# A change to a kernel

A Trainium2 kernel in Tile. Each change is traced through the code before it is run; then its result is given, and at the end why.

## The inputs

From the reference program:

~~~python
D_MODEL = 1024
BATCH = 1
SEQ = 256
DEPTH = 2
N_MIXERS = 2
N_RG_LAYERS = (DEPTH + 1) // 2
N_NSA_LAYERS = DEPTH // 2
RMS_EPS = 1e-6
D_FF = 4 * D_MODEL
D_RNN = D_MODEL
RG_BLOCKS = 4
RG_BLOCK_W = D_RNN // RG_BLOCKS
CONV_W = 4
RG_C = 8.0
N_HEADS = 16
HEAD_DIM = D_MODEL // N_HEADS
N_KV_GROUPS = 4
HEADS_PER_GROUP = N_HEADS // N_KV_GROUPS
CMP_LEN = 32
CMP_STRIDE = 16
CMP_RATIO = CMP_LEN // CMP_STRIDE
SLC_LEN = 64
N_SELECT = 16
WINDOW = 512
Q_BLOCK = 128
Q_COLS = N_HEADS * HEAD_DIM
KV_COLS = N_KV_GROUPS * HEAD_DIM
GATE_COLS = 3 * N_HEADS
NSA_IN_COLS = Q_COLS + 6 * KV_COLS + GATE_COLS
ALIBI_MAX = 8.0
NEG_INF = -1e30
FORCE_BONUS = 1e4
kernel_name = 'hybrid_rglru_nsa_trunk'
~~~

The reference program's inputs, by name, type and shape:

~~~text
x: float32 [1, 256, 1024]
norm_mix: float32 [2, 1024]
norm_ffn: float32 [2, 1024]
norm_final: float32 [1024]
rg_w_in: float32 [1, 1024, 2048]
rg_conv_w: float32 [1, 4, 1024]
rg_conv_b: float32 [1, 1024]
rg_w_a: float32 [1, 4, 256, 256]
rg_b_a: float32 [1, 1024]
rg_w_x: float32 [1, 4, 256, 256]
rg_b_x: float32 [1, 1024]
rg_lambda: float32 [1, 1024]
rg_w_out: float32 [1, 1024, 1024]
nsa_w_in: float32 [1, 1024, 2608]
nsa_b_gate: float32 [1, 48]
nsa_pe_k: float32 [1, 32, 64]
nsa_pe_v: float32 [1, 32, 64]
nsa_w1_k: float32 [1, 2048, 64]
nsa_w2_k: float32 [1, 64, 64]
nsa_w1_v: float32 [1, 2048, 64]
nsa_w2_v: float32 [1, 64, 64]
nsa_w_out: float32 [1, 1024, 1024]
mlp_w_up: float32 [2, 1024, 4096]
mlp_w_down: float32 [2, 4096, 1024]
~~~

## The kernel

This version passes the check below. Parts that the changes do not touch are left out, as marked.

~~~python
from contextlib import ExitStack
import numpy as np
import concourse.bass as bass
import concourse.tile as tile
from concourse import mybir
from concourse._compat import with_exitstack
F32 = mybir.dt.float32
F32R = mybir.dt.float32r
AF = mybir.ActivationFunctionType
OP = mybir.AluOpType
AX = mybir.AxisListType
PSUM = bass.MemoryType.PSUM
P = 128
S = 256
D = 1024
KC = D // P
NF = 32
NH = 16
NEG = -1e30
EPS = 1e-6
NVCOL = 560
NB = 15
NCP = 16
V_GM, V_GF, V_GL = 0, 16, 32
V_CW, V_CB, V_BA, V_BX, V_LAM = 40, 72, 80, 88, 96
V_PEK, V_PEV, V_BG = 104, 120, 136
V_N = 184
C_ID, C_D0, C_D1, C_DC, C_MC, C_BM, C_QS, C_SL = 0, 128, 256, 512, 544, 576, 584, 592
C_N = 608
# ... lines 30 to 46 left out
def mlp_pieces(i):
    return [("up%d" % i, m) for m in range(NF)] + [("dn%d" % i, m * 4 + j) for m in range(8) for j in range(4)]
def piece_cols(name):
    return 2 * NVCOL if name == "v" else 1024
@with_exitstack
def trunk_kernel(ctx: ExitStack, tc: tile.TileContext, x_in, vec_in, const_in, w2_in, wts, out):
# ... lines 53 to 55 left out
    consts = ctx.enter_context(tc.tile_pool(name="consts", bufs=1))
    xpool = ctx.enter_context(tc.tile_pool(name="xres", bufs=1))
    hpool = ctx.enter_context(tc.tile_pool(name="hsplit", bufs=1))
    raw = ctx.enter_context(tc.tile_pool(name="raw", bufs=5))
    wsp = ctx.enter_context(tc.tile_pool(name="wsplit", bufs=7))
    spool = ctx.enter_context(tc.tile_pool(name="stats", bufs=1))
# ... lines 62 to 65 left out
    WMAX = 2 * NVCOL
    def issue(parts=1):
        i = state["dma"]
        if i >= len(order):
            return
        n = piece_cols(order[i][0])
        t = raw.tile([P, WMAX], F32, name="raw", tag="raw")
        src = wts[offs[i]:offs[i + 1]].rearrange("(p n) -> p n", p=P)
        for a in range(0, n, n // parts):
            nc.sync.dma_start(t[:, a:a + n // parts], src[:, a:a + n // parts])
        raws[i] = t
        state["dma"] += 1
    def split_hi(eng=None):
# ... lines 79 to 84 left out
        hi = wsp.tile([P, WMAX], F32R, name="whi", tag="whi")
        lo = wsp.tile([P, WMAX], F32R, name="wlo", tag="wlo")
# ... lines 87 to 91 left out
        state["split"] += 1
    def split_lo(eng=None):
        i = state["lo"]
        if i >= state["split"]:
            return
        n = piece_cols(order[i][0])
        hi, lo = ready[i]
        (eng or dve).tensor_tensor(lo[:, :n], raws.pop(i)[:, :n], hi[:, :n].bitcast(F32), op=OP.subtract)
        state["lo"] += 1
    deferred = []
    def later(fn):
        deferred.append(fn)
    def flush():
        todo, deferred[:] = deferred[:], []
        for fn in todo:
            fn()
    def tick(lo=None, hi=None):
        split_lo(lo)
        flush()
        split_hi(hi)
    def get(name, idx):
        i = state["get"]
        assert order[i] == (name, idx), (order[i], name, idx)
        state["get"] += 1
        assert state["lo"] > i
        return ready.pop(i)
    def mm3(ps, wh, wl, xh, xl, start, stop):
        pe.matmul(ps, wh, xh, start=start, stop=False)
        pe.matmul(ps, wh, xl, start=False, stop=False)
        pe.matmul(ps, wl, xh, start=False, stop=stop)
    vec = consts.tile([P, V_N], F32, name="vec")
    xt = xpool.tile([P, KC, S], F32, name="xt")
    nc.scalar.dma_start(vec, vec_in)
    nc.sync.dma_start(xt[:, 0:2], x_in[:, 0:2])
    issue(2)
    for k in (2, 4, 6):
        nc.scalar.dma_start(xt[:, k:k + 2], x_in[:, k:k + 2])
    for _ in range(3):
        issue()
    cst = consts.tile([P, C_N], F32, name="cst")
    w2raw = consts.tile([64, 192], F32, name="w2raw")
    ones = consts.tile([P, P], F32, name="ones")
    pool.memset(ones, 1.0)
    epst = consts.tile([P, 1], F32, name="epst")
    pool.memset(epst, EPS)
    hh = hpool.tile([P, KC, S], F32R, name="hh")
    hl = hpool.tile([P, KC, S], F32R, name="hl")
    acc = spool.tile([P, S], F32, name="acc")
    rstd = spool.tile([P, S + 2], F32, name="rstd")
    def chunk_stats(m):
        if m == 0:
            pool.tensor_tensor(acc, xt[:, 0], xt[:, 0], op=OP.mult)
        else:
            sq = spool.tile([P, S], F32, name="sq", tag="sq", bufs=2)
            pool.tensor_tensor(sq, xt[:, m], xt[:, m], op=OP.mult)
            pool.tensor_tensor(acc, acc, sq, op=OP.add)
    def chunk_h(m, gcol):
        g = vec[:, gcol + m:gcol + m + 1]
        act.activation(hh[:, m], xt[:, m], AF.Identity, scale=g)
        dve.scalar_tensor_tensor(hl[:, m], xt[:, m], g, hh[:, m].bitcast(F32), op0=OP.mult, op1=OP.subtract)
    def stats_mm(ps, natural=False):
        pe.matmul(ps[:, :S], ones, acc, start=True, stop=True)
        if natural:
            for i in range(2):
                pe.matmul(ps[:, S + i:S + i + 1], acc[:, i * P:(i + 1) * P], ones[:, 0:1], start=True, stop=True)
    def stats_fin(ps, natural=False):
        n = S + 2 if natural else S
        act.activation(rstd[:, :n], ps[:, :n], AF.Sqrt, bias=epst, scale=1.0 / D)
        dve.reciprocal(rstd[:, :n], rstd[:, :n])
    rs = rstd[:, :S]
    def proj(z, name, idx, kk=None, after_first=None):
        wh, wl = get(name, idx)
        for k in range(KC):
            w = slice(k * P, (k + 1) * P)
            mm3(z, wh[:, w], wl[:, w], hh[:, k], hl[:, k], k == 0, k == KC - 1)
    def residual(z, m):
        dve.tensor_tensor(xt[:, m], xt[:, m], z, op=OP.add)
    def split_first():
        hi = wsp.tile([P, WMAX], F32R, name="whi", tag="whi")
        lo = wsp.tile([P, WMAX], F32R, name="wlo", tag="wlo")
        r = raws.pop(0)
        for a in (0, 512):
            w = slice(a, a + 512)
            dve.tensor_copy(hi[:, w], r[:, w])
            dve.tensor_tensor(lo[:, w], r[:, w], hi[:, w].bitcast(F32), op=OP.subtract)
            yield
        ready[0] = (hi, lo)
        state["split"] = state["lo"] = 1
    with tc.tile_pool(name="x2", bufs=1) as x2p:
        x2 = x2p.tile([P, KC, S], F32, name="x2")
# ... lines 182 to 200 left out
    with ExitStack() as ph:
        rg = ph.enter_context(tc.tile_pool(name="rg", bufs=1))
        tmp = ph.enter_context(tc.tile_pool(name="rgtmp", bufs=2))
        zps = ph.enter_context(tc.tile_pool(name="rgz", bufs=6, space=PSUM))
        sps = ph.enter_context(tc.tile_pool(name="rgs", bufs=1, space=PSUM))
        lam = vec[:, V_LAM:V_LAM + 8]
        sp = rg.tile([P, 8], F32, name="sp")
        nsp = rg.tile([P, 8], F32, name="nsp")
        e8 = rg.tile([P, 8], F32, name="e8")
        s8 = rg.tile([P, 8], F32, name="s8")
        s2 = rg.tile([P, 8], F32, name="s2")
        ac = rg.tile([P, 8], F32, name="ac")
        dve.scalar_tensor_tensor(e8, lam, -1.0, lam, op0=OP.mult, op1=OP.max)
        act.activation(e8, e8, AF.Exp, scale=-1.0)
        dve.tensor_scalar(s8, e8, 2.0, None, op0=OP.add)
        dve.reciprocal(s8, s8)
        dve.tensor_tensor(s8, s8, e8, op=OP.mult)
        dve.tensor_tensor(s2, s8, s8, op=OP.mult)
        NT = 9
        dve.tensor_scalar(ac, s2, 1.0 / (2 * NT + 1), 1.0 / (2 * NT - 1), op0=OP.mult, op1=OP.add)
        for j in range(NT - 2, -1, -1):
            dve.tensor_tensor(ac, ac, s2, op=OP.mult)
            dve.tensor_scalar(ac, ac, 1.0 / (2 * j + 1), None, op0=OP.add)
        dve.tensor_tensor(ac, ac, s8, op=OP.mult)
        dve.tensor_scalar(sp, lam, -1.0, 0.0, op0=OP.mult, op1=OP.max)
        dve.scalar_tensor_tensor(sp, ac, 2.0, sp, op0=OP.mult, op1=OP.add)
        dve.tensor_scalar(nsp, sp, -8.0, None, op0=OP.mult)
        dve.tensor_scalar(sp, sp, 8.0, None, op0=OP.mult)
        st = sps.tile([P, 512], F32, name="st", tag="st")
        r_t, i_t, t_t, a_t, y_t = ({} for _ in range(5))
        xb, xbh, xbl = {}, {}, {}
        def rtile(d, key, name, bufs=8, dt=F32):
            d[key] = rg.tile([P, S], dt, name=name, tag=name, bufs=bufs)
            return d[key]
        def xb_chunk(m):
            z = zps.tile([P, S], F32, name="z", tag="z")
            proj(z, "in", 8 + m)
            if m == 0:
                stats_mm(st)
                stats_fin(st)
            tick(pool if m in (1, 2, 4, 5, 7) else None)
            xp = tmp.tile([P, S + 3], F32, name="xp", tag="xp")
            pool.memset(xp[:, :3], 0.0)
            dve.tensor_tensor(xp[:, 3:], z, rs, op=OP.mult)
            c = rtile(xb, m, "xb", bufs=8)
            cw = lambda i: vec[:, V_CW + i * 8 + m:V_CW + i * 8 + m + 1]
            act.activation(c, xp[:, 3:], AF.Identity, bias=vec[:, V_CB + m:V_CB + m + 1], scale=cw(3))
            def conv():
                for i in range(3):
                    dve.scalar_tensor_tensor(c, xp[:, i:i + S], cw(i), c, op0=OP.mult, op1=OP.add)
                hi, lo = rtile(xbh, m, "xbh", dt=F32R), rtile(xbl, m, "xbl", dt=F32R)
                dve.tensor_copy(hi, c)
                dve.tensor_tensor(lo, c, hi.bitcast(F32), op=OP.subtract)
            later(conv)
        def gate_block(b):
            wh, wl = get("gate", b)
            for mo in range(2):
                m = 2 * b + mo
                for which in range(2):
                    z = zps.tile([P, S], F32, name="z", tag="z")
                    for k in range(2):
                        o = ((which * 2 + mo) * 2 + k) * P
                        mm3(z, wh[:, o:o + P], wl[:, o:o + P], xbh[2 * b + k], xbl[2 * b + k], k == 0, k == 1)
                    if which == 0:
                        act.activation(rtile(r_t, m, "r", bufs=8), z, AF.Sigmoid, bias=vec[:, V_BA + m:V_BA + m + 1])
                    else:
                        act.activation(rtile(i_t, m, "i"), z, AF.Sigmoid, bias=vec[:, V_BX + m:V_BX + m + 1])
                pool.tensor_tensor(i_t[m], i_t[m], xb[m], op=OP.mult)
                act.activation(rtile(t_t, m, "t"), r_t[m], AF.Tanh, scale=sp[:, m:m + 1])
            tick(pool)
        def lru_exp(ms):
            for m in ms:
                a_t[m] = r_t[m]
                act.activation(a_t[m], r_t[m], AF.Exp, scale=nsp[:, m:m + 1])
                a2 = tmp.tile([P, S], F32, name="a2", tag="a2")
                pool.tensor_tensor(a2, a_t[m], a_t[m], op=OP.mult)
                dve.scalar_tensor_tensor(t_t[m], a2, 1.0, t_t[m], op0=OP.add, op1=OP.mult)
        def lru_scan(ms):
            for m in ms:
                act.activation(t_t[m], t_t[m], AF.Sqrt)
                dve.tensor_tensor(i_t[m], i_t[m], t_t[m], op=OP.mult)
                dve.tensor_tensor_scan(t_t[m], a_t[m], i_t[m], 0.0, op0=OP.mult, op1=OP.add)
        def y_chunk(m, eng=None):
            z = zps.tile([P, S], F32, name="z", tag="z")
            proj(z, "in", m)
            tick(eng)
            dve.tensor_tensor(rtile(y_t, m, "y"), z, rs, op=OP.mult)
        ph_, pl_ = {}, {}
        def y_gelu(ms):
            for m in ms:
                act.activation(y_t[m], y_t[m], AF.Gelu_apprx_tanh)
                dve.tensor_tensor(y_t[m], y_t[m], t_t[m], op=OP.mult)
                hi, lo = rtile(ph_, m, "xbh", dt=F32R), rtile(pl_, m, "xbl", dt=F32R)
                dve.tensor_copy(hi, y_t[m])
                dve.tensor_tensor(lo, y_t[m], hi.bitcast(F32), op=OP.subtract)
        for m in range(8):
            xb_chunk(m)
        gate_block(0)
        gate_block(1)
        lru_exp(range(0, 4))
        y_chunk(0)
        lru_scan(range(0, 4))
        gate_block(2)
        gate_block(3)
        lru_exp(range(4, 8))
        y_chunk(1, pool)
        lru_scan(range(4, 8))
        y_chunk(2, pool)
        y_chunk(3)
        y_chunk(4, pool)
        y_gelu(range(0, 4))
        y_chunk(5)
# ... lines 313 to 316 left out
        for m in range(8):
            z = zps.tile([P, S], F32, name="z", tag="z")
            wh, wl = get("out", m)
            for k in range(KC):
                w = slice(k * P, (k + 1) * P)
                mm3(z, wh[:, w], wl[:, w], ph_[k], pl_[k], k == 0, k == KC - 1)
            tick()
            residual(z, m)
            chunk_h(m, V_GF)
            chunk_stats(m)
    def mlp(layer, epilogue):
        with ExitStack() as ph:
            up = ph.enter_context(tc.tile_pool(name="up%d" % layer, bufs=1))
            tmp = ph.enter_context(tc.tile_pool(name="mtmp%d" % layer, bufs=2))
            zps = ph.enter_context(tc.tile_pool(name="mz%d" % layer, bufs=6, space=PSUM))
            sps = ph.enter_context(tc.tile_pool(name="ms%d" % layer, bufs=1, space=PSUM))
            uh = [up.tile([P, S], F32R, name="uh", tag="uh", bufs=NF) for _ in range(NF)]
            ul = [up.tile([P, S], F32R, name="ul", tag="ul", bufs=NF) for _ in range(NF)]
            st = sps.tile([P, 512], F32, name="st", tag="st")
            for m in range(NF):
                z = zps.tile([P, S], F32, name="z", tag="z")
                proj(z, "up%d" % layer, m)
                if m == 0:
                    stats_mm(st)
                    stats_fin(st)
                tick()
                t = tmp.tile([P, S], F32, name="t", tag="t")
                dve.scalar_tensor_tensor(t, z, 0.0, rs, op0=OP.max, op1=OP.mult)
                u = tmp.tile([P, S], F32, name="u", tag="u")
                act.activation(u, t, AF.Square)
                act.activation(uh[m], t, AF.Square)
                later(lambda u=u, m=m: dve.tensor_tensor(ul[m], u, uh[m].bitcast(F32), op=OP.subtract))
            for m in range(8):
                z = zps.tile([P, S], F32, name="z", tag="z")
                for j in range(4):
                    wh, wl = get("dn%d" % layer, m * 4 + j)
                    for k in range(8):
                        w = slice(k * P, (k + 1) * P)
                        mm3(z, wh[:, w], wl[:, w], uh[j * 8 + k], ul[j * 8 + k],
                            j == 0 and k == 0, j == 3 and k == 7)
                    tick()
                residual(z, m)
                epilogue(m)
    def to_mix(m):
        chunk_h(m, V_GM + 8)
        chunk_stats(m)
    mlp(0, to_mix)
    with ExitStack() as ph:
        at = ph.enter_context(tc.tile_pool(name="at", bufs=1))
        fps = ph.enter_context(tc.tile_pool(name="fz", bufs=2, space=PSUM))
        kh = at.tile([P, 4, 2 * S + NCP], F32R, name="kh")
        kl = at.tile([P, 4, 2 * S + NCP], F32R, name="kl")
        pool.memset(kl.bitcast(F32), 0.0)
        vh = at.tile([P, 2, 2, S], F32R, name="vh")
        vl = at.tile([P, 2, 2, S], F32R, name="vl")
        gts = at.tile([P, 2, NH, 3], F32, name="gts")
        bdh = [at.tile([P, 512], F32R, name="bdh%d" % p) for p in range(2)]
        bdl = [at.tile([P, 512], F32R, name="bdl%d" % p) for p in range(2)]
        identf = cst[:, C_ID:C_ID + P]
        idr = at.tile([P, P], F32R, name="idr")
        dmr = at.tile([P, P + S], F32R, name="dmr")
# ... lines 378 to 381 left out
        def qchunk(c, z):
            t = at.tile([P, S], F32, name="qt", tag="t", bufs=2)
            dve.scalar_tensor_tensor(t, z, cst[:, C_QS + c:C_QS + c + 1], rs, op0=OP.mult, op1=OP.mult)
            a = sa[c] = at.tile([P, S], F32R, name="sa", tag="sa", bufs=6)
            b = sb[c] = at.tile([P, S], F32R, name="sb", tag="sb", bufs=6)
            act.copy(a[:64], t[:64])
            act.copy(b[64:], t[64:])
            def lo():
                dve.tensor_tensor(a[64:], t[:64], a[:64].bitcast(F32), op=OP.subtract)
                dve.tensor_tensor(b[:64], t[64:], b[64:].bitcast(F32), op=OP.subtract)
            later(lo)
        def kchunk(gp, br, z):
            t = at.tile([P, S], F32, name="kt", tag="t", bufs=2)
            dve.tensor_tensor(t, z, rs, op=OP.mult)
            cs = slice(br * S, (br + 1) * S)
            for hf in range(2):
                own, oth = slice(hf * 64, hf * 64 + 64), slice(64 - hf * 64, 128 - hf * 64)
                g = gp * 2 + hf
                act.copy(kh[own, g, cs], t[own])
                act.copy(kh[oth, g, cs], t[own])
                def lo(own=own, g=g):
                    dve.tensor_tensor(kl[own, g, cs], t[own], kh[own, g, cs].bitcast(F32), op=OP.subtract)
                later(lo)
        with ExitStack() as pre:
            ct = pre.enter_context(tc.tile_pool(name="ct", bufs=1))
            pps = pre.enter_context(tc.tile_pool(name="pre_ps", bufs=1, space=PSUM))
            st = pps.tile([P, 512], F32, name="st", tag="m", bufs=2)
            ZW = 62
            def compress_z(zf, gp, z):
                for hf in range(2):
                    g = gp * 2 + hf
                    own = slice(hf * 64, hf * 64 + 64)
                    dst = zf[:, g * NB:(g + 1) * NB].rearrange("p n l -> p (n l)")
                    dve.tensor_tensor(dst[:64], z[own, :240], rs[own, :240], op=OP.mult)
                    dve.tensor_tensor(dst[64:], z[own, 16:], rs[own, 16:], op=OP.mult)
            def compress_split(which, zf):
                pecol = V_PEK if which == 0 else V_PEV
                pool.tensor_copy(zf[:, 60], vec[:, pecol:pecol + 16])
                pool.memset(zf[:, 61], 0.0)
                zh = ct.tile([P, ZW, 16], F32R, name="zh", tag="zh%d" % which)
                zl = ct.tile([P, ZW, 16], F32R, name="zl", tag="zl%d" % which)
                act.copy(zh, zf)
                dve.tensor_tensor(zl, zf, zh.bitcast(F32), op=OP.subtract)
                return zh, zl
            def compress_mm(which, zh, zl):
                wh, wl = get("w1k" if which == 0 else "w1v", 0)
                hp = pps.tile([64, 512], F32, name="hp", tag="m", bufs=2)
                for l in range(16):
                    w = slice(l * 64, (l + 1) * 64)
                    mm3(hp[:, :ZW], wh[:, w], wl[:, w], zh[:, :, l], zl[:, :, l], l == 0, l == 15)
                tick()
                cb = ct.tile([64, 2], F32, name="cb", tag="cb%d" % which)
                dve.tensor_copy(cb, hp[:, 60:62])
                hid = ct.tile([64, 4, NCP], F32, name="hid", tag="hid%d" % which)
                pool.memset(hid, 0.0)
                act.activation(hid[:, :, :NB], hp[:, :60].rearrange("p (g n) -> p g n", g=4),
                               AF.Gelu_apprx_tanh, bias=cb[:, 0:1])
                return hid
            w2h = ct.tile([64, 192], F32R, name="w2h")
            w2l = ct.tile([64, 192], F32R, name="w2l")
            act.copy(w2h, w2raw)
            dve.tensor_tensor(w2l, w2raw, w2h.bitcast(F32), op=OP.subtract)
            def kc_out(hid):
                h_h = ct.tile([64, 4 * NCP], F32R, name="hkh")
                h_l = ct.tile([64, 4 * NCP], F32R, name="hkl")
# ... lines 447 to 449 left out
                o = pps.tile([P, 4 * NCP], F32, name="kco", tag="m", bufs=2)
# ... lines 451 to 453 left out
                for hf in range(2):
                    own = slice(hf * 64, hf * 64 + 64)
                    dve.tensor_tensor(kl[own, hf::2, 2 * S:], o4[own, hf::2],
                                      kh[own, hf::2, 2 * S:].bitcast(F32), op=OP.subtract)
            def vc_out(hid):
                rep = ct.tile([64, 4, 4, NCP], F32R, name="hvh")
                repl = ct.tile([64, 4, 4, NCP], F32R, name="hvl")
                hb = hid[:, :, None, :].to_broadcast([64, 4, 4, NCP])
                for g in range(4):
                    hb = hid[:, g, None, :].to_broadcast([64, 4, NCP])
                    act.copy(rep[:, g], hb)
                    dve.tensor_tensor(repl[:, g], hb, rep[:, g].bitcast(F32), op=OP.subtract)
                for p in range(2):
                    lh = rep[:, 2 * p:2 * p + 2].rearrange("p g c n -> p (g c n)")
                    ll = repl[:, 2 * p:2 * p + 2].rearrange("p g c n -> p (g c n)")
                    o = pps.tile([P, 64], F32, name="vco", tag="m", bufs=2)
                    mm3(o, lh, ll, w2h[:, P:], w2l[:, P:], True, True)
                    bd = ct.tile([P, 8, 64], F32, name="bd", tag="bd")
                    dve.tensor_tensor(bd, o[:, None, :].to_broadcast([P, 8, 64]),
                                      cst[:, C_BM:C_BM + 8, None].to_broadcast([P, 8, 64]), op=OP.mult)
                    bf = bd.rearrange("p j e -> p (j e)")
                    act.copy(bdh[p], bf)
                    dve.tensor_tensor(bdl[p], bf, bdh[p].bitcast(F32), op=OP.subtract)
            zks = []
            for i, nm in enumerate(("ck", "cv")):
                zf = ct.tile([P, ZW, 16], F32, name="zf", tag="zf")
                for gp in range(2):
                    z = fps.tile([P, S], F32, name="z", tag="z")
                    proj(z, nm, gp)
                    if i == 0 and gp == 0:
                        stats_mm(st, True)
                        stats_fin(st, True)
                    tick()
                    compress_z(zf, gp, z)
                zks.append(compress_split(i, zf))
            zk, zv = zks
            for br, nm in enumerate(("ks", "kw")):
                z = fps.tile([P, S], F32, name="z", tag="z")
                proj(z, nm, 0)
                tick()
                kchunk(0, br, z)
            vz = [[pps.tile([P, 512], F32, name="vz", tag="vz%d%d" % (h, b)) for b in range(2)] for h in range(2)]
            for i in range(4):
                wh, wl = get("v", i)
                for kk in range(2):
                    k = 2 * i + kk
                    for h in range(2):
                        ts_ = slice(h * P, (h + 1) * P)
                        for b, (c0, n) in enumerate(((0, S + 48), (S + 48, S))):
                            ws = slice(kk * NVCOL + c0, kk * NVCOL + c0 + n)
                            ps = vz[h][b][:, :n]
                            pe.matmul(ps, hh[:, k, ts_], wh[:, ws], start=(k == 0), stop=False)
                            pe.matmul(ps, hh[:, k, ts_], wl[:, ws], start=False, stop=False)
                            pe.matmul(ps, hl[:, k, ts_], wh[:, ws], start=False, stop=(k == KC - 1))
                tick()
            for h in range(2):
                rc = rstd[:, S + h:S + h + 1]
                dve.scalar_tensor_tensor(gts[:, h].rearrange("p a b -> p (a b)"), vz[h][0][:, S:S + 48], rc,
                                         vec[:, V_BG:V_BG + 48], op0=OP.mult, op1=OP.add)
                for b in range(2):
                    act.activation(vh[:, h, b], vz[h][b][:, :S], AF.Identity, scale=rc)
                    dve.scalar_tensor_tensor(vl[:, h, b], vz[h][b][:, :S], rc, vh[:, h, b].bitcast(F32),
                                             op0=OP.mult, op1=OP.subtract)
            gflat = gts.rearrange("p h a b -> p (h a b)")
            hid_k = compress_mm(0, *zk)
            for c in range(4):
                z = fps.tile([P, S], F32, name="z", tag="z")
                proj(z, "q", c)
                tick()
                qchunk(c, z)
                if c == 0:
# ... lines 525 to 530 left out
        at2 = ph.enter_context(tc.tile_pool(name="at2", bufs=1))
        s0p = ph.enter_context(tc.tile_pool(name="s0p", bufs=1, space=PSUM))
        s1p = ph.enter_context(tc.tile_pool(name="s1p", bufs=1, space=PSUM))
        app = ph.enter_context(tc.tile_pool(name="app", bufs=1, space=PSUM))
        oh = [at2.tile([P, S], F32R, name="oh", tag="oh", bufs=8) for _ in range(8)]
        ol = [at2.tile([P, S], F32R, name="ol", tag="ol", bufs=8) for _ in range(8)]
# ... lines 537 to 539 left out
        def cmp_softmax(p):
            sc = app.tile([P, 8, 2, NCP], F32, name="sc", tag="ct")
            for c in range(4):
                for hf in range(2):
                    x = (sb if hf else sa)[4 * p + c]
                    g = 2 * p + hf
                    for qc in range(2):
                        o = sc[:, hf * 4 + c, qc]
                        qs = slice(qc * P, (qc + 1) * P)
                        pe.matmul(o, x[:, qs], kh[:, g, 2 * S:], start=True, stop=False)
                        pe.matmul(o, x[:, qs], kl[:, g, 2 * S:], start=False, stop=True)
            s = at2.tile([P, 8, 2, NCP], F32, name="cs", tag="cs", bufs=1)
            dc = cst[:, None, C_DC:C_DC + 32].to_broadcast([P, 8, 32])
            mc = cst[:, None, C_MC:C_MC + 32].to_broadcast([P, 8, 32])
            sl = cst[:, C_SL + 8 * p:C_SL + 8 * p + 8, None].to_broadcast([P, 8, 32])
            f3 = lambda t: t.rearrange("p j q n -> p j (q n)")
            f2 = lambda t: t.rearrange("p j q n -> p (j q) n")
            dve.tensor_tensor(f3(s), f3(sc), dc, op=OP.add)
            mx = at2.tile([P, 16], F32, name="cmx", tag="cmx", bufs=1)
            dve.tensor_reduce(mx, f2(s), axis=AX.X, op=OP.max)
            dve.tensor_tensor(f2(s), f2(s), mx[:, :, None].to_broadcast([P, 16, NCP]), op=OP.subtract)
            dve.tensor_tensor(f3(s), f3(s), sl, op=OP.mult)
            act.activation(f3(s), f3(s), AF.Exp)
            dve.tensor_tensor(f3(s), f3(s), mc, op=OP.mult)
            dve.tensor_reduce(mx, f2(s), axis=AX.X, op=OP.add)
            dve.tensor_scalar(mx, mx, 1e-30, None, op0=OP.max)
            dve.reciprocal(mx, mx)
            for g in range(2):
                h0 = (2 * p + g) * 4
                dve.tensor_tensor(mx[:, g * 8:(g + 1) * 8].rearrange("p (c q) -> p c q", c=4),
                                  mx[:, g * 8:(g + 1) * 8].rearrange("p (c q) -> p c q", c=4),
                                  gts[:, :, h0:h0 + 4, 0].rearrange("p q c -> p c q"), op=OP.mult)
            sq_ = at2.tile([P, 2, 8, NCP], F32, name="cs2", tag="cs2", bufs=1)
            for qc in range(2):
                dve.tensor_tensor(sq_[:, qc], s[:, :, qc],
                                  mx.rearrange("p (j q) -> p j q", q=2)[:, :, qc, None].to_broadcast([P, 8, NCP]),
                                  op=OP.mult)
            return sq_
        def cmp_transpose(p, sq_):
            ct_ = app.tile([P, S], F32, name="ctp", tag="ct")
            for qc in range(2):
                pe.transpose(ct_[:, qc * P:(qc + 1) * P], sq_[:, qc].rearrange("p j n -> p (j n)"), identf)
            pch[p] = at2.tile([P, S], F32R, name="pch", tag="pch", bufs=2)
            pcl[p] = at2.tile([P, S], F32R, name="pcl", tag="pcl", bufs=2)
            act.copy(pch[p], ct_)
            dve.tensor_tensor(pcl[p], ct_, pch[p].bitcast(F32), op=OP.subtract)
        def scores(s):
            p, c, hf = heads[s]
            g = 2 * p + hf
            h = g * 4 + c
            slope = float(2.0 ** (-8.0 * (h + 1) / 16))
            x = (sb if hf else sa)[4 * p + c]
            mx = at2.tile([P, 8], F32, name="mx", tag="mx", bufs=2)
            sm = at2.tile([P, 8], F32, name="sm", tag="sm", bufs=3)
            pt = at2.tile([P, 6 * P], F32, name="pt", tag="pt", bufs=3)
            pt_[s] = (pt, sm, h)
            for qc in range(2):
                nk = (qc + 1) * P
                sp_ = (s1p if qc else s0p).tile([P, 2, nk], F32, name="s%d" % qc, tag="s")
                qs = slice(qc * P, (qc + 1) * P)
                krow = lambda t, r: t[r, g, :2 * S].rearrange("p (b k) -> p b k", b=2)[:, :, :nk]
                dm = dmr[:, qc * P:qc * P + nk]
                pe.matmul(sp_, x[:, qs], krow(kh, slice(0, P)), start=True, stop=False)
                pe.matmul(sp_, x[:, qs], krow(kl, slice(0, P)), start=False, stop=False)
                pe.matmul(sp_, idr, dm[:, None, :].to_broadcast([P, 2, nk]), start=False, stop=True)
                mq = mx[:, 2 * qc:2 * qc + 2]
                dve.tensor_reduce(mq, sp_, axis=AX.X, op=OP.max)
                dve.tensor_scalar(mq, mq, -slope, None, op0=OP.mult)
                for b in range(2):
                    o = (qc * 2 * P) + b * nk
                    act.activation(pt[:, o:o + nk], sp_[:, b], AF.Exp, bias=mx[:, 2 * qc + b:2 * qc + b + 1],
                                   scale=slope, accum_out=sm[:, 2 * qc + b:2 * qc + b + 1])
        def rescale(s):
            pt, sm, h = pt_[s]
            dve.tensor_scalar(sm[:, :4], sm[:, :4], 1e-30, None, op0=OP.max)
            dve.reciprocal(sm[:, :4], sm[:, :4])
            s2_ = sm[:, :4].rearrange("p (q b) -> p q b", q=2)
            dve.tensor_tensor(s2_, s2_, gts[:, :, h, 1:3], op=OP.mult)
            for qc in range(2):
                nk = (qc + 1) * P
                v = pt[:, qc * 2 * P:qc * 2 * P + 2 * nk].rearrange("p (b k) -> p b k", b=2)
                pool.tensor_tensor(v, v, sm[:, 2 * qc:2 * qc + 2, None].to_broadcast([P, 2, nk]), op=OP.mult)
        def transposes(s):
            pt, _, _ = pt_.pop(s)
            pth_[s], ptl_[s] = [], []
            for b in range(2):
                tp = app.tile([P, 3 * P], F32, name="tp", tag="tp%d" % b)
                for i, o in enumerate((b * P, 2 * P + b * S, 2 * P + b * S + P)):
                    pe.transpose(tp[:, i * P:(i + 1) * P], pt[:, o:o + P], identf)
                hi = at2.tile([P, 3 * P], F32R, name="pth", tag="pth", bufs=4)
                lo = at2.tile([P, 3 * P], F32R, name="ptl", tag="ptl", bufs=4)
                act.copy(hi, tp)
                dve.tensor_tensor(lo, tp, hi.bitcast(F32), op=OP.subtract)
                pth_[s].append(hi)
                ptl_[s].append(lo)
        def pv(s):
            p, c, hf = heads[s]
            g = 2 * p + hf
            j = hf * 4 + c
            cc = 4 * p + c
            o = app.tile([64, S], F32, name="o", tag="o")
            b64 = slice(j * 64, (j + 1) * 64)
            mm3(o, bdh[p][:, b64], bdl[p][:, b64], pch[p], pcl[p], True, False)
            gs = slice(g * 64, (g + 1) * 64)
            for b in range(2):
                hi, lo = pth_[s][b], ptl_[s][b]
                mm3(o, vh[:, 0, b, gs], vl[:, 0, b, gs], hi[:, :S], lo[:, :S], False, False)
                mm3(o[:, P:], vh[:, 1, b, gs], vl[:, 1, b, gs], hi[:, S:], lo[:, S:], False, b == 1)
            own = slice(hf * 64, hf * 64 + 64)
            act.copy(oh[cc][own], o)
            dve.tensor_tensor(ol[cc][own], o, oh[cc][own].bitcast(F32), op=OP.subtract)
        fillers = []
        def add_proj(name, idx, done):
            box = {}
            def part(i):
                def run():
                    if i == 0:
                        box["w"] = get(name, idx)
                        box["z"] = fps.tile([P, S], F32, name="z", tag="z")
                    wh, wl = box["w"]
                    for k in (2 * i, 2 * i + 1):
                        w = slice(k * P, (k + 1) * P)
                        mm3(box["z"], wh[:, w], wl[:, w], hh[:, k], hl[:, k], k == 0, k == KC - 1)
                    if i == 3:
                        tick()
                        done(box["z"])
                return run
            fillers.extend(part(i) for i in range(4))
        for br, nm in enumerate(("ks", "kw")):
            add_proj(nm, 1, lambda z, br=br: kchunk(1, br, z))
        for c in range(4, 8):
            add_proj("q", c, lambda z, c=c: qchunk(c, z))
        obox = {}
        def out_part(half, m, done):
            def part(i):
                def run():
                    key = (half, m // 2)
                    if key not in obox:
                        obox[key] = get("o%d" % half, m // 2)
                    if i == 0:
                        obox["z"] = fps.tile([P, S], F32, name="z", tag="z")
                    wh, wl = obox[key]
                    for kk in (2 * i, 2 * i + 1):
                        o = (m % 2) * 512 + kk * P
                        k = half * 4 + kk
                        mm3(obox["z"], wh[:, o:o + P], wl[:, o:o + P], oh[k], ol[k], kk == 0, kk == 3)
                    if i == 1:
                        if m % 2:
                            tick()
                        done(obox["z"])
                return run
            return [part(0), part(1)]
        late = []
        for m in range(8):
            late += out_part(0, m, lambda z, m=m: residual(z, m))
        def fill(n):
            for _ in range(n):
                if fillers:
                    fillers.pop(0)()
        sqs = {}
        quota = {**{s: 3 for s in range(8)}, **{s: 2 for s in range(11, 19)}}
        for s in range(19):
            if s < 16:
                scores(s)
            if s in (0, 8):
                flush()
                sqs[s // 8] = cmp_softmax(s // 8)
            if s == 11:
                fillers += late
            nf = quota.get(s, 0)
            fill((nf + 1) // 2)
            if 1 <= s <= 16:
                rescale(s - 1)
            if 2 <= s <= 17:
                transposes(s - 2)
            if s in (2, 10):
                cmp_transpose(s // 8, sqs[s // 8])
            fill(nf // 2)
            if s >= 3:
                pv(s - 3)
        fill(99)
        for m in range(8):
            for f in out_part(1, m, lambda z, m=m: residual(z, m)):
                f()
            chunk_h(m, V_GF + 8)
            chunk_stats(m)
    fin = ctx.enter_context(tc.tile_pool(name="fin", bufs=1))
    xg = fin.tile([P, KC, S], F32, name="xg")
    sq7 = fin.tile([P, S], F32, name="sq7")
    def to_final(m):
        if m < KC - 1:
            chunk_stats(m)
        else:
            dve.tensor_tensor(sq7, xt[:, m], xt[:, m], op=OP.mult)
        act.activation(xg[:, m], xt[:, m], AF.Identity, scale=vec[:, V_GL + m:V_GL + m + 1])
    mlp(1, to_final)
    fp = ctx.enter_context(tc.tile_pool(name="finps", bufs=1, space=PSUM))
    st = fp.tile([P, 512], F32, name="st")
    pe.matmul(st[:, :S], ones, acc, start=True, stop=False)
    pe.matmul(st[:, :S], ones, sq7, start=False, stop=True)
    stats_fin(st)
    rb = rs[:, None, :]
    for eng, q, a, n in ((dve, nc.sync, 0, 3), (pool, nc.scalar, 6, 2), (dve, nc.sync, 3, 3)):
        eng.tensor_tensor(xg[:, a:a + n], xg[:, a:a + n], rb.to_broadcast([P, n, S]), op=OP.mult)
        q.dma_start(out[:, a:a + n], xg[:, a:a + n])
def _chunk(w, m):
    return w[:, m * P:(m + 1) * P].reshape(-1, P, P).transpose(1, 0, 2).reshape(P, -1)
def _arrange(inp):
    f = {k: np.asarray(v) for k, v in inp.items()}
    x = f["x"][0]
    xT = np.ascontiguousarray(x.reshape(S, KC, P).transpose(2, 1, 0))
    cols = lambda v: v.reshape(-1, P).T
    dup = lambda a: np.concatenate([a, a], axis=0)
    pe2 = lambda a: np.concatenate([a[:16].T, a[16:].T], axis=0)
    vec = np.concatenate([
        cols(f["norm_mix"][0]), cols(f["norm_mix"][1]), cols(f["norm_ffn"][0]), cols(f["norm_ffn"][1]),
        cols(f["norm_final"]),
# ... lines 757 to 796 left out
        half = int(name[1])
# ... lines 798 to 808 left out
    for qc in range(2):
# ... lines 810 to 824 left out
def kernel(**inputs):
# ... lines 826 to 829 left out
    for i, a in enumerate(_arrange(inputs)):
        arrays["in_%d_dram" % i] = a
        args.append(nc.dram_tensor("in_%d_dram" % i, a.shape, mybir.dt.from_np(a.dtype), kind="ExternalInput").ap())
    args.append(nc.dram_tensor("out_0_dram", (P, KC, S), F32, kind="ExternalOutput").ap())
# ... lines 834 to 839 left out
~~~

## The check

Each version is built for the chip and then run in the instruction-level simulator with its race detector on. The run must end, and the outputs must be finite and agree with the reference within bounds. A version can fail by a data race, a semaphore race, a deadlock, NaN or inf, wrong values, a read of memory that it has not written, or a refusal by the build. The simulator fills memory that was never written with NaN and refuses most reads of bytes that still belong to an earlier tile. Tile gives a tile its slot at its first write; tiles of one tag take their slots in the order in which the code first writes them, while other ready work may be reordered; a deadlock over slots is found when the kernel is built.

## Change 1, to the kernel above

~~~diff
--- before.py
+++ after.py
@@ -138,22 +138,30 @@
     hl = hpool.tile([P, KC, S], F32R, name="hl")
     acc = spool.tile([P, S], F32, name="acc")
     rstd = spool.tile([P, S + 2], F32, name="rstd")
-    def chunk_stats(m):
-        if m == 0:
-            pool.tensor_tensor(acc, xt[:, 0], xt[:, 0], op=OP.mult)
+    sqs = [spool.tile([P, S], F32, name="sq%d" % i) for i in range(2)]
+    def chunk_stats(m, eng="pool"):
+        dst = acc if m == 0 else sqs[m % 2]
+        if m == KC - 1:
+            dve.tensor_tensor(dst, xt[:, m], xt[:, m], op=OP.mult)
+            return
+        if eng == "act":
+            act.activation(dst, xt[:, m], AF.Square)
         else:
-            sq = spool.tile([P, S], F32, name="sq", tag="sq", bufs=2)
-            pool.tensor_tensor(sq, xt[:, m], xt[:, m], op=OP.mult)
-            pool.tensor_tensor(acc, acc, sq, op=OP.add)
+            pool.tensor_tensor(dst, xt[:, m], xt[:, m], op=OP.mult)
+        if m:
+            pool.tensor_tensor(acc, acc, dst, op=OP.add)
     def chunk_h(m, gcol):
         g = vec[:, gcol + m:gcol + m + 1]
         act.activation(hh[:, m], xt[:, m], AF.Identity, scale=g)
         dve.scalar_tensor_tensor(hl[:, m], xt[:, m], g, hh[:, m].bitcast(F32), op0=OP.mult, op1=OP.subtract)
-    def stats_mm(ps, natural=False):
-        pe.matmul(ps[:, :S], ones, acc, start=True, stop=True)
-        if natural:
-            for i in range(2):
-                pe.matmul(ps[:, S + i:S + i + 1], acc[:, i * P:(i + 1) * P], ones[:, 0:1], start=True, stop=True)
+    def stats_mm(ps, natural=False, parts=2):
+        srcs = (acc, sqs[1])[:parts]
+        for j, t in enumerate(srcs):
+            pe.matmul(ps[:, :S], ones, t, start=(j == 0), stop=(j == parts - 1))
+        for i in range(2 if natural else 0):
+            for j, t in enumerate(srcs):
+                pe.matmul(ps[:, S + i:S + i + 1], t[:, i * P:(i + 1) * P], ones[:, 0:1],
+                          start=(j == 0), stop=(j == parts - 1))
     def stats_fin(ps, natural=False):
         n = S + 2 if natural else S
         act.activation(rstd[:, :n], ps[:, :n], AF.Sqrt, bias=epst, scale=1.0 / D)
@@ -232,26 +240,33 @@
         def rtile(d, key, name, bufs=8, dt=F32):
             d[key] = rg.tile([P, S], dt, name=name, tag=name, bufs=bufs)
             return d[key]
-        def xb_chunk(m):
+        def xb_mm(m):
             z = zps.tile([P, S], F32, name="z", tag="z")
             proj(z, "in", 8 + m)
-            if m == 0:
-                stats_mm(st)
-                stats_fin(st)
-            tick(pool if m in (1, 2, 4, 5, 7) else None)
-            xp = tmp.tile([P, S + 3], F32, name="xp", tag="xp")
-            pool.memset(xp[:, :3], 0.0)
-            dve.tensor_tensor(xp[:, 3:], z, rs, op=OP.mult)
-            c = rtile(xb, m, "xb", bufs=8)
-            cw = lambda i: vec[:, V_CW + i * 8 + m:V_CW + i * 8 + m + 1]
-            act.activation(c, xp[:, 3:], AF.Identity, bias=vec[:, V_CB + m:V_CB + m + 1], scale=cw(3))
-            def conv():
-                for i in range(3):
-                    dve.scalar_tensor_tensor(c, xp[:, i:i + S], cw(i), c, op0=OP.mult, op1=OP.add)
-                hi, lo = rtile(xbh, m, "xbh", dt=F32R), rtile(xbl, m, "xbl", dt=F32R)
-                dve.tensor_copy(hi, c)
-                dve.tensor_tensor(lo, c, hi.bitcast(F32), op=OP.subtract)
-            later(conv)
+            return z
+        cw = lambda i, m: vec[:, V_CW + i * 8 + m:V_CW + i * 8 + m + 1]
+        xps = {}
+        def tap(m, i):
+            dve.scalar_tensor_tensor(xb[m], xps[m][:, i:i + S], cw(i, m), xb[m], op0=OP.mult, op1=OP.add)
+        def xb_step(m, z, lo=None):
+            if m - 1 in xb:
+                tap(m - 1, 0)
+            if m - 2 in xb:
+                dve.tensor_copy(rtile(xbh, m - 2, "xbh", dt=F32R), xb[m - 2])
+            if m - 1 in xb:
+                tap(m - 1, 1)
+            if m < 8:
+                xps[m] = xp = tmp.tile([P, S + 3], F32, name="xp", tag="xp", bufs=3)
+                pool.memset(xp[:, :3], 0.0)
+                dve.tensor_tensor(xp[:, 3:], z, rs, op=OP.mult)
+            if m - 1 in xb:
+                tap(m - 1, 2)
+            if m - 2 in xb:
+                dve.tensor_tensor(rtile(xbl, m - 2, "xbl", dt=F32R), xb[m - 2], xbh[m - 2].bitcast(F32),
+                                  op=OP.subtract)
+            if m < 8:
+                act.activation(rtile(xb, m, "xb"), xps[m][:, 3:], AF.Identity,
+                               bias=vec[:, V_CB + m:V_CB + m + 1], scale=cw(3, m))
         def gate_block(b):
             wh, wl = get("gate", b)
             for mo in range(2):
@@ -267,19 +282,28 @@
                         act.activation(rtile(i_t, m, "i"), z, AF.Sigmoid, bias=vec[:, V_BX + m:V_BX + m + 1])
                 pool.tensor_tensor(i_t[m], i_t[m], xb[m], op=OP.mult)
                 act.activation(rtile(t_t, m, "t"), r_t[m], AF.Tanh, scale=sp[:, m:m + 1])
-            tick(pool)
+            tick(None, dve)
         def lru_exp(ms):
+            a2s = []
             for m in ms:
                 a_t[m] = r_t[m]
                 act.activation(a_t[m], r_t[m], AF.Exp, scale=nsp[:, m:m + 1])
-                a2 = tmp.tile([P, S], F32, name="a2", tag="a2")
-                pool.tensor_tensor(a2, a_t[m], a_t[m], op=OP.mult)
-                dve.scalar_tensor_tensor(t_t[m], a2, 1.0, t_t[m], op0=OP.add, op1=OP.mult)
+                a2 = tmp.tile([P, S], F32, name="a2", tag="a2", bufs=2)
+                a2s.append((m, a2))
+                dve.tensor_tensor(a2, a_t[m], a_t[m], op=OP.mult)
+                if len(a2s) == 2:
+                    for mm, aa in a2s:
+                        dve.scalar_tensor_tensor(t_t[mm], aa, 1.0, t_t[mm], op0=OP.add, op1=OP.mult)
+                    a2s = []
         def lru_scan(ms):
+            ms = list(ms)
             for m in ms:
                 act.activation(t_t[m], t_t[m], AF.Sqrt)
-                dve.tensor_tensor(i_t[m], i_t[m], t_t[m], op=OP.mult)
-                dve.tensor_tensor_scan(t_t[m], a_t[m], i_t[m], 0.0, op0=OP.mult, op1=OP.add)
+            for a in range(0, len(ms), 2):
+                for m in ms[a:a + 2]:
+                    dve.tensor_tensor(i_t[m], i_t[m], t_t[m], op=OP.mult)
+                for m in ms[a:a + 2]:
+                    dve.tensor_tensor_scan(t_t[m], a_t[m], i_t[m], 0.0, op0=OP.mult, op1=OP.add)
         def y_chunk(m, eng=None):
             z = zps.tile([P, S], F32, name="z", tag="z")
             proj(z, "in", m)
@@ -287,15 +311,32 @@
             dve.tensor_tensor(rtile(y_t, m, "y"), z, rs, op=OP.mult)
         ph_, pl_ = {}, {}
         def y_gelu(ms):
+            ms = list(ms)
             for m in ms:
                 act.activation(y_t[m], y_t[m], AF.Gelu_apprx_tanh)
-                dve.tensor_tensor(y_t[m], y_t[m], t_t[m], op=OP.mult)
-                hi, lo = rtile(ph_, m, "xbh", dt=F32R), rtile(pl_, m, "xbl", dt=F32R)
-                dve.tensor_copy(hi, y_t[m])
-                dve.tensor_tensor(lo, y_t[m], hi.bitcast(F32), op=OP.subtract)
-        for m in range(8):
-            xb_chunk(m)
+            for a in range(0, len(ms), 2):
+                pr = ms[a:a + 2]
+                for m in pr:
+                    dve.tensor_tensor(y_t[m], y_t[m], t_t[m], op=OP.mult)
+                for m in pr:
+                    dve.tensor_copy(rtile(ph_, m, "xbh", dt=F32R), y_t[m])
+                for m in pr:
+                    dve.tensor_tensor(rtile(pl_, m, "xbl", dt=F32R), y_t[m], ph_[m].bitcast(F32), op=OP.subtract)
+        zq = []
+        for m in range(3):
+            zq.append(xb_mm(m))
+            tick(pool if m else None)
+        stats_mm(st, parts=1)
+        stats_fin(st)
+        for m in range(3):
+            xb_step(m, zq[m])
+        for m in range(3, 8):
+            z = xb_mm(m)
+            tick(pool if m != 5 else None)
+            xb_step(m, z)
         gate_block(0)
+        xb_step(8, None)
+        xb_step(9, None)
         gate_block(1)
         lru_exp(range(0, 4))
         y_chunk(0)
@@ -478,19 +519,19 @@
             for i, nm in enumerate(("ck", "cv")):
                 zf = ct.tile([P, ZW, 16], F32, name="zf", tag="zf")
                 for gp in range(2):
-                    z = fps.tile([P, S], F32, name="z", tag="z")
+                    z = pps.tile([P, 512], F32, name="cz", tag="vz%d%d" % (i, gp))[:, :S]
                     proj(z, nm, gp)
                     if i == 0 and gp == 0:
                         stats_mm(st, True)
                         stats_fin(st, True)
-                    tick()
+                    tick(pool)
                     compress_z(zf, gp, z)
                 zks.append(compress_split(i, zf))
             zk, zv = zks
             for br, nm in enumerate(("ks", "kw")):
-                z = fps.tile([P, S], F32, name="z", tag="z")
+                z = fps.tile([P, 512], F32, name="z", tag="z")[:, :S]
                 proj(z, nm, 0)
-                tick()
+                tick(pool)
                 kchunk(0, br, z)
             vz = [[pps.tile([P, 512], F32, name="vz", tag="vz%d%d" % (h, b)) for b in range(2)] for h in range(2)]
             for i in range(4):
@@ -517,7 +558,7 @@
             gflat = gts.rearrange("p h a b -> p (h a b)")
             hid_k = compress_mm(0, *zk)
             for c in range(4):
-                z = fps.tile([P, S], F32, name="z", tag="z")
+                z = fps.tile([P, 512], F32, name="z", tag="z")[:, :S]
                 proj(z, "q", c)
                 tick()
                 qchunk(c, z)
@@ -595,7 +636,8 @@
             pt_[s] = (pt, sm, h)
             for qc in range(2):
                 nk = (qc + 1) * P
-                sp_ = (s1p if qc else s0p).tile([P, 2, nk], F32, name="s%d" % qc, tag="s")
+                sp_ = (s1p if qc else s0p).tile([P, 512], F32, name="s%d" % qc, tag="s")
+                sp_ = sp_[:, :2 * nk].rearrange("p (b k) -> p b k", b=2)
                 qs = slice(qc * P, (qc + 1) * P)
                 krow = lambda t, r: t[r, g, :2 * S].rearrange("p (b k) -> p b k", b=2)[:, :, :nk]
                 dm = dmr[:, qc * P:qc * P + nk]
@@ -655,13 +697,13 @@
                 def run():
                     if i == 0:
                         box["w"] = get(name, idx)
-                        box["z"] = fps.tile([P, S], F32, name="z", tag="z")
+                        box["z"] = fps.tile([P, 512], F32, name="z", tag="z")[:, :S]
                     wh, wl = box["w"]
                     for k in (2 * i, 2 * i + 1):
                         w = slice(k * P, (k + 1) * P)
                         mm3(box["z"], wh[:, w], wl[:, w], hh[:, k], hl[:, k], k == 0, k == KC - 1)
                     if i == 3:
-                        tick()
+                        tick(pool)
                         done(box["z"])
                 return run
             fillers.extend(part(i) for i in range(4))
@@ -677,7 +719,8 @@
                     if key not in obox:
                         obox[key] = get("o%d" % half, m // 2)
                     if i == 0:
-                        obox["z"] = fps.tile([P, S], F32, name="z", tag="z")
+                        zp, zt = ((fps, "z"), (fps, "z"), (s0p, "s"), (s1p, "s"))[m % 4 if half else 0]
+                        obox["z"] = zp.tile([P, 512], F32, name="oz", tag=zt)[:, :S]
                     wh, wl = obox[key]
                     for kk in (2 * i, 2 * i + 1):
                         o = (m % 2) * 512 + kk * P
@@ -685,7 +728,7 @@
                         mm3(obox["z"], wh[:, o:o + P], wl[:, o:o + P], oh[k], ol[k], kk == 0, kk == 3)
                     if i == 1:
                         if m % 2:
-                            tick()
+                            tick(pool if half == 0 or m % 4 == 1 else None)
                         done(obox["z"])
                 return run
             return [part(0), part(1)]
@@ -696,14 +739,14 @@
             for _ in range(n):
                 if fillers:
                     fillers.pop(0)()
-        sqs = {}
+        csm = {}
         quota = {**{s: 3 for s in range(8)}, **{s: 2 for s in range(11, 19)}}
         for s in range(19):
             if s < 16:
                 scores(s)
-            if s in (0, 8):
-                flush()
-                sqs[s // 8] = cmp_softmax(s // 8)
+            flush()
+            if s in (1, 9):
+                csm[s // 8] = cmp_softmax(s // 8)
             if s == 11:
                 fillers += late
             nf = quota.get(s, 0)
@@ -712,8 +755,8 @@
                 rescale(s - 1)
             if 2 <= s <= 17:
                 transposes(s - 2)
-            if s in (2, 10):
-                cmp_transpose(s // 8, sqs[s // 8])
+            if s in (3, 11):
+                cmp_transpose(s // 8, csm[s // 8])
             fill(nf // 2)
             if s >= 3:
                 pv(s - 3)
@@ -722,21 +765,16 @@
             for f in out_part(1, m, lambda z, m=m: residual(z, m)):
                 f()
             chunk_h(m, V_GF + 8)
-            chunk_stats(m)
+            chunk_stats(m, "act")
     fin = ctx.enter_context(tc.tile_pool(name="fin", bufs=1))
     xg = fin.tile([P, KC, S], F32, name="xg")
-    sq7 = fin.tile([P, S], F32, name="sq7")
     def to_final(m):
-        if m < KC - 1:
-            chunk_stats(m)
-        else:
-            dve.tensor_tensor(sq7, xt[:, m], xt[:, m], op=OP.mult)
+        chunk_stats(m)
         act.activation(xg[:, m], xt[:, m], AF.Identity, scale=vec[:, V_GL + m:V_GL + m + 1])
     mlp(1, to_final)
     fp = ctx.enter_context(tc.tile_pool(name="finps", bufs=1, space=PSUM))
     st = fp.tile([P, 512], F32, name="st")
-    pe.matmul(st[:, :S], ones, acc, start=True, stop=False)
-    pe.matmul(st[:, :S], ones, sq7, start=False, stop=True)
+    stats_mm(st)
     stats_fin(st)
     rb = rs[:, None, :]
     for eng, q, a, n in ((dve, nc.sync, 0, 3), (pool, nc.scalar, 6, 2), (dve, nc.sync, 3, 3)):
~~~

### Trace

1. Hunks in diff order.
 - `sqs` pair plus new `chunk_stats(m, eng)`; `stats_mm` gains `parts`: SBUF pool "stats", tiles `acc`, `sq0`, `sq1`, bank `st`.
 - `xb_chunk` becomes `xb_mm`/`tap`/`xb_step`: tags "xp" (bufs 3), "xb", "xbh", "xbl", PSUM tag "z".
 - Gate blocks use `tick(None, dve)`; `lru_exp`, `lru_scan`, `y_gelu` are reordered in pairs: tags "a2", "t", "xbh", "xbl".
 - RG driver: three projections, then stats, then steps 0 to 9.
 - Compression z moves from `fps` to tags "vz00" to "vz11"; `fps` and score tiles become [P, 512] and are sliced.
 - `out_part(1, ...)` rotates over `fps`, `s0p`, `s1p`; several ticks move the lo split to `pool`.
 - The head loop flushes every trip; cmp work moves one trip later; dict renamed `csm`.
 - The tail drops `sq7` and calls `stats_mm(st)`.

2. Sum of squares. For m=0, `dst` is `acc` and `if m:` skips the add. For m=1..6 the square goes to `sqs[m % 2]` and is added to `acc`. For m=7, `sqs[1]` gets the square on `dve` and the function returns. So `acc` holds chunks 0 to 6 and `sqs[1]` chunk 7; the m=5 content was already added, and Tile orders the DVE write after that Pool read. `stats_mm` with `parts=2` sums `acc` and `sqs[1]`. Callers after a residual loop: mlp 0, attention, mlp 1 and the tail, all with the default 2. Each sees all eight chunks. The list without a tag has the form of `bdh`, so the two names give two slots, the same bytes as the old "sq" with bufs=2.

3. The first call has `parts=1`. Does `acc` hold all eight chunks there? Its writer lies in lines 182 to 200, left out. The old code at that place used `acc` alone, and those left-out lines are unchanged. If those lines called `chunk_stats`, chunk 7 would be lost, but the `x2` tile of [P, KC, S] there indicates separate squares. Nothing printed contradicts `parts=1`.

4. PSUM groups in `stats_mm`. With `natural`, the order in bank `st` is: columns 0..255 start, stop; column 256 start, stop; column 257 start, stop. The Trainium skill's PSUM page says a first-matmul flag clears written-bits over the whole bank and not data, so an open group in that bank would be damaged. Here each two-matmul group ends before the next start, because j is the inner loop, and matmuls run in program order. The j=1 matmul finds its own column's bit set and adds. Sound.

5. `xb_step` by hand. Step 0: `-1 in xb` is false; `xp[0]` written; `xb[0]` made. Step 1: tap(0,0), tap(0,1), `xp[1]`, tap(0,2), `xb[1]`. Step 2: taps of 1, `xbh[0]` and `xbl[0]` from a finished `xb[0]`. Step 7: taps of 6, split of 5. `gate_block(0)` needs splits 0 and 1: present. Step 8: taps of 7, split of 6, no new xp. Step 9: `8 in xb` false, split of 7. `gate_block(1)` needs 2 and 3. Taps 0, 1, 2 follow the bias activation as before, so the sum order is kept.
 "xp": step m writes `xp[m]` while `xp[m-1]` is still read; the slot of `xp[m-3]` had its last tap in step m-2. Three slots suffice. Growth is about 1 KiB per partition.

6. Can three z tiles held before `stats_mm` block PE? `zps` has 6 slots; z 0 to 2 take three and `st` has its own pool. `stats_mm` waits only on `acc`. The get/tick alternation is still one tick per get, so `assert state["lo"] > i` sees the same counts. The old deferred `conv` is gone and nothing in this phase relies on it.

7. `tick(None, dve)`: `split_hi` takes `dve`. Its body is left out, so the method called on `dve` is not visible; the parameter exists already. No finding.

8. `lru_exp`: two a2 tiles per pair; both are read before the third is written. Four heads leave an empty list, so nothing is dropped. `lru_scan` makes all Sqrts first; `t_t[m]` is read by the product and then overwritten by its own scan. `y_gelu`: "xbh" and "xbl" are written in m order, and the first reuse comes after all gate blocks, the last readers. Closed.

9. Compression z. "cz" takes "vz00", "vz01" for ck and "vz10", "vz11" for cv, one bank each. Banks: fz 2 + m 2 + vz 4 = 8, as before. `vz` tiles are first written later in the code than cz and wait for `compress_z`, whose reads depend on nothing after them. No cycle. `z[own, :240]` indexes a sliced AP as `rs[own, :240]` does.

10. Scores. `sp_[:, :2 * nk]` is 256 columns for qc=0 and 512 for qc=1, inside one bank; the rearrangement gives [P, 2, nk], and `sp_[:, b]` is a run of nk. All three matmuls cover the same region, start on the first.

11. Does the cmp delay starve `pv` or hold slots? At s=1, `cmp_softmax(0)`; at s=3, `cmp_transpose(0)` is written before `pv(0)`. At s=9 and s=11 the same for p=1: `pv(8)` is at s=11, after its `pch`. Keys 1//8, 3//8 are 0 and 9//8, 11//8 are 1. Tag "ct" alternates sc, ctp, sc, ctp, so each release precedes.
 "sa" has bufs=6: chunk 6 reuses chunk 0's slot. Parts 16 to 19 belong to chunk 6, and part 19 runs at s=6, after the softmax at s=1. The `heads` lines are left out, but `scores` did not move.

12. Flush every trip. The last pending `lo` from chunk 7 at s=7 is flushed at s=8 after `scores(8)`, the old place, and `cmp_softmax(1)` at s=9 is later. Elsewhere flushing is only earlier. The bufs=2 "t" tiles are therefore freed no later.

13. `out_part`. Half 0 always picks index 0, `fps`. Half 1: m=0,1,4,5 use `fps`, 2 and 6 `s0p`, 3 and 7 `s1p`, all inside the open `ph`. m=2 waits for the last scores(15) reads, m=6 for `residual(z, 2)`; neither depends on later PE work. `obox["z"]` is replaced only after part 1 of the previous m.

14. Engines. Pool is given only SBUF operands, among them xt, acc, sqs, raw and hi/lo tiles. Products that read z stay on `dve`; ScalarE's Square reads SBUF. Does the rename matter? The later `sqs = {}` in the same function would have rebound the closure used by `chunk_stats`; `csm` avoids that.

15. Weighing. No fault followed from any printed line. The riskiest new access is `stats_mm` reading `sqs[1]`, closed by `if m == KC - 1` writing the last square there. The residual risk is in left-out lines: `split_hi` with `dve` and the first `acc`. The forecast is that the version passes.

Verdict before the run: it passes the check (chance of passing: 87 in 100).

### Result

The version passed the check.

## Why change 1 passed

A near version read memory that it had not written, or went out of bounds:

~~~text
RuntimeError: Attempt to read data for sbuf tensor sa_4389 (id: 622) accessed memory that's potentially conflicting with
  - ul_1469 (line 375, id: 269)
  - ul_1470 (line 375, id: 270)
~~~

From that version to this one:

~~~diff
--- before.py
+++ after.py
@@ -745,4 +745,5 @@
             if s < 16:
                 scores(s)
+            flush()
             if s in (1, 9):
                 csm[s // 8] = cmp_softmax(s // 8)
~~~

The place that could break most easily is the later `cmp_softmax`. `qchunk` writes `a[:64]` and `b[64:]` at once and leaves `a[64:]` and `b[:64]` to `later(lo)`. The matmuls of `cmp_softmax(0)` read all 128 partitions of `sa` and `sb` for chunks 0 to 3.

On the printed lines, chunk 3's `lo` is still queued when the head loop starts. The kernel before the change ran `flush()` at s=0, just ahead of `cmp_softmax(0)`. In the near version that call is absent and the softmax stands at s=1. Trip 0 runs three filler parts, and `tick()` sits in the fourth, which runs at s=1 after the softmax. So the upper half of chunk 3's `sa` is read before it is written.

The message fits: `sa_4389` still overlaps `ul_1469` and `ul_1470`, tiles of an earlier MLP. The chunk is not named; likely it is chunk 3. Chunk 7, queued at s=7 with no tick before `cmp_softmax(1)` at s=9, has the same gap.

The restored `flush()` on every trip empties the queue at s=0 and s=8. The deciding rule comes from the code, that deferred writes must be issued before the reader, and from the check's refusal to read bytes of an earlier tile.

On a chip. No chip run of this version is shown, and a pass in the simulator leaves that open.

The trace in hindsight. The forecast was right. Step 12 decided it: it follows chunk 7's pending `lo` to the flush at s=8, ahead of `cmp_softmax(1)` at s=9. It does not name chunk 3 at loop entry, whose `lo` the flush at s=0 issues before `cmp_softmax(0)` at s=1; "Elsewhere flushing is only earlier" holds.

Step 6 is false in "`stats_mm` waits only on `acc`": its matmuls also read `ones`, filled by `pool.memset(ones, 1.0)`. Step 8 is wrong to say "Four heads": `lru_exp(range(0, 4))` walks four chunks of the recurrent layer; its count and its empty list hold.

Step 3 guesses at the writer of `acc` in lines left out, and step 7 leaves the body of `split_hi` open. The pass settles both doubts for the simulator.

To carry over. When a reader of tiles with deferred half-writes is moved to another loop trip, list which deferred closures are still queued at the first trip and at each later read, and find the `flush()` or `tick()` that issues them first.
